# Conformer convolution: rescheduling the provisional channel mean and the first centering passes in the layer-norm preparation

A Trainium2 kernel in Tile, reviewed for correctness before it was run.

## The reference

~~~python
import math
import jax
import jax.numpy as jnp
from jax import lax
import numpy as np
D_MODEL = 1024
BATCH = 1
SEQ = 512
DEPTH = 2
GRID_W = 64
CTX_LEN = 256
N_MIXERS = 4
HEAD_DIM = 64
GQA_HEADS = 16
GQA_KV_HEADS = 4
CONV_WIDTH = 31
DIFF_HEADS = 8
DIFF_V_DIM = 2 * HEAD_DIM
SWA_HEADS = 16
SWA_KV_HEADS = 4
WINDOW = 128
Q_BLOCK = 128
D_FF = 4 * D_MODEL
ROPE_THETA = 10000.0
EPS = 1e-6
NEG_INF = -1e30
kernel_name = 'hybrid_interleaved_dit_prefix_trunk'
def _n_layers_of(m):
    return (DEPTH - m + N_MIXERS - 1) // N_MIXERS
def rms_norm(x, g):
    xf = x.astype(jnp.float32)
    y = xf * lax.rsqrt(jnp.mean(xf * xf, axis=-1, keepdims=True) + EPS)
    return (y * g.astype(jnp.float32)).astype(x.dtype)
def layer_norm(x, g, b):
    xf = x.astype(jnp.float32)
    mu = jnp.mean(xf, axis=-1, keepdims=True)
    var = jnp.mean(jnp.square(xf - mu), axis=-1, keepdims=True)
    y = (xf - mu) * lax.rsqrt(var + EPS)
    return (y * g.astype(jnp.float32) + b.astype(jnp.float32)).astype(x.dtype)
def modulate(x, g, shift, scale):
    return rms_norm(x, g) * (1 + scale) + shift
def rope_2d(rows, dim):
    row = jnp.repeat(jnp.arange(rows, dtype=jnp.float32), GRID_W)
    col = jnp.tile(jnp.arange(GRID_W, dtype=jnp.float32), rows)
    half = dim // 2
    inv = 1.0 / jnp.power(ROPE_THETA, jnp.arange(0, half, 2, dtype=jnp.float32) / half)
    ang = jnp.concatenate([row[:, None] * inv, col[:, None] * inv], axis=-1)
    return jnp.cos(ang), jnp.sin(ang)
def apply_rope(x, cos, sin):
    shp = x.shape
    extra = x.ndim - 3
    tab = (1, cos.shape[0]) + (1,) * extra + (cos.shape[1],)
    c, s = cos.reshape(tab), sin.reshape(tab)
    xf = x.astype(jnp.float32).reshape(shp[:-1] + (shp[-1] // 2, 2))
    x1, x2 = xf[..., 0], xf[..., 1]
    out = jnp.stack([x1 * c - x2 * s, x1 * s + x2 * c], axis=-1).reshape(shp)
    return out.astype(x.dtype)
def _to_blocks(x):
    b, t = x.shape[:2]
    return jnp.moveaxis(x.reshape((b, t // Q_BLOCK, Q_BLOCK) + x.shape[2:]), 1, 0)
def _from_blocks(x):
    x = jnp.moveaxis(x, 0, 1)
    return x.reshape((x.shape[0], x.shape[1] * x.shape[2]) + x.shape[3:])
def gqa_project(h, w_qkv, q_g, k_g, n_heads, n_kv):
    b, t = h.shape[:2]
    q, k, v = jnp.split(h @ w_qkv, [n_heads * HEAD_DIM, (n_heads + n_kv) * HEAD_DIM], axis=-1)
    q = rms_norm(q.reshape(b, t, n_kv, n_heads // n_kv, HEAD_DIM), q_g)
    k = rms_norm(k.reshape(b, t, n_kv, HEAD_DIM), k_g)
    return q, k, v.reshape(b, t, n_kv, HEAD_DIM)
def gqa_scores(q, k):
    return jnp.einsum('bqhgd,bkhd->bhgqk', q, k, preferred_element_type=jnp.float32) / math.sqrt(q.shape[-1])
def gqa_attend(q, k, v):
    p = jax.nn.softmax(gqa_scores(q, k), axis=-1)
    return jnp.einsum('bhgqk,bkhd->bqhgd', p.astype(v.dtype), v)
def mixer_dense_gqa(h, hc, w_qkv, q_g, k_g, w_o, cos, sin, need_ctx):
    b, t = h.shape[:2]
    q, k, v = gqa_project(h, w_qkv, q_g, k_g, GQA_HEADS, GQA_KV_HEADS)
    q, k = apply_rope(q, cos, sin), apply_rope(k, cos, sin)
    qc, kc, vc = gqa_project(hc, w_qkv, q_g, k_g, GQA_HEADS, GQA_KV_HEADS)
    k_all = jnp.concatenate([kc, k], axis=1)
    v_all = jnp.concatenate([vc, v], axis=1)
    o = _from_blocks(lax.map(lambda qb: gqa_attend(qb, k_all, v_all), _to_blocks(q)))
    y = o.reshape(b, t, -1) @ w_o
    yc = gqa_attend(qc, kc, vc).reshape(b, hc.shape[1], -1) @ w_o if need_ctx else None
    return y, yc
def conformer_conv(h, w_pw1, b_pw1, w_dw, b_dw, ln_g, ln_b, w_pw2, b_pw2):
    a, g = jnp.split(h @ w_pw1 + b_pw1, 2, axis=-1)
    u = a * jax.nn.sigmoid(g)
    u = lax.conv_general_dilated(u, w_dw[:, None, :].astype(u.dtype), window_strides=(1,),
                                 padding=[(CONV_WIDTH // 2, CONV_WIDTH // 2)],
                                 dimension_numbers=('NWC', 'WIO', 'NWC'),
                                 feature_group_count=u.shape[-1]) + b_dw
    u = jax.nn.silu(layer_norm(u, ln_g, ln_b))
    return u @ w_pw2 + b_pw2
def mixer_conformer(h, hc, w_pw1, b_pw1, w_dw, b_dw, ln_g, ln_b, w_pw2, b_pw2, need_ctx):
    y = conformer_conv(h, w_pw1, b_pw1, w_dw, b_dw, ln_g, ln_b, w_pw2, b_pw2)
    yc = conformer_conv(hc, w_pw1, b_pw1, w_dw, b_dw, ln_g, ln_b, w_pw2, b_pw2) if need_ctx else None
    return y, yc
def diff_project(h, w_qkv, q_g, k_g):
    b, t = h.shape[:2]
    q, k, v = jnp.split(h @ w_qkv, 3, axis=-1)
    q = rms_norm(q.reshape(b, t, DIFF_HEADS, 2, HEAD_DIM), q_g)
    k = rms_norm(k.reshape(b, t, DIFF_HEADS, 2, HEAD_DIM), k_g)
    return q, k, v.reshape(b, t, DIFF_HEADS, DIFF_V_DIM)
def diff_attend(q, k, v, lam):
    s = jnp.einsum('bqhcd,bkhcd->bchqk', q, k, preferred_element_type=jnp.float32) / math.sqrt(HEAD_DIM)
    p = jax.nn.softmax(s, axis=-1)
    a = p[:, 0] - lam * p[:, 1]
    return jnp.einsum('bhqk,bkhd->bqhd', a.astype(v.dtype), v)
def mixer_diff(h, hc, w_qkv, q_g, k_g, lq1, lk1, lq2, lk2, subln_g, w_o, lam_init, cos, sin, need_ctx):
    b, t = h.shape[:2]
    f32 = jnp.float32
    lam = (jnp.exp(jnp.sum(lq1.astype(f32) * lk1.astype(f32)))
           - jnp.exp(jnp.sum(lq2.astype(f32) * lk2.astype(f32))) + lam_init)
    q, k, v = diff_project(h, w_qkv, q_g, k_g)
    q, k = apply_rope(q, cos, sin), apply_rope(k, cos, sin)
    qc, kc, vc = diff_project(hc, w_qkv, q_g, k_g)
    k_all = jnp.concatenate([kc, k], axis=1)
    v_all = jnp.concatenate([vc, v], axis=1)
    def out(o):
        return (rms_norm(o, subln_g) * (1.0 - lam_init)).reshape(o.shape[0], o.shape[1], -1) @ w_o
    o = _from_blocks(lax.map(lambda qb: diff_attend(qb, k_all, v_all, lam), _to_blocks(q)))
    y = out(o)
    yc = out(diff_attend(qc, kc, vc, lam)) if need_ctx else None
    return y, yc
def mixer_window_gqa(h, hc, w_qkv, q_g, k_g, sink, w_o, cos, sin, need_ctx):
    b, t = h.shape[:2]
    q, k, v = gqa_project(h, w_qkv, q_g, k_g, SWA_HEADS, SWA_KV_HEADS)
    q, k = apply_rope(q, cos, sin), apply_rope(k, cos, sin)
    qc, kc, vc = gqa_project(hc, w_qkv, q_g, k_g, SWA_HEADS, SWA_KV_HEADS)
    sink_logit = sink.astype(jnp.float32).reshape(1, SWA_KV_HEADS, SWA_HEADS // SWA_KV_HEADS, 1, 1)
    span = Q_BLOCK + 2 * WINDOW
    pad = ((0, 0), (WINDOW, WINDOW), (0, 0), (0, 0))
    k_pad, v_pad = jnp.pad(k, pad), jnp.pad(v, pad)
    rel = jnp.arange(span)[None, :] - WINDOW - jnp.arange(Q_BLOCK)[:, None]
    in_band = jnp.abs(rel) <= WINDOW
    n_ctx = kc.shape[1]
    def with_sink(s):
        col = jnp.broadcast_to(sink_logit, s.shape[:-1] + (1,))
        return jax.nn.softmax(jnp.concatenate([s, col], axis=-1), axis=-1)[..., :-1]
    def block(args):
        i, qb = args
        start = i * Q_BLOCK
        kb = lax.dynamic_slice_in_dim(k_pad, start, span, axis=1)
        vb = lax.dynamic_slice_in_dim(v_pad, start, span, axis=1)
        kpos = start - WINDOW + jnp.arange(span)
        valid = in_band & ((kpos >= 0) & (kpos < t))[None, :]
        s = jnp.concatenate([jnp.where(valid, gqa_scores(qb, kb), NEG_INF), gqa_scores(qb, kc)], axis=-1)
        p = with_sink(s).astype(v.dtype)
        return (jnp.einsum('bhgqk,bkhd->bqhgd', p[..., :span], vb)
                + jnp.einsum('bhgqk,bkhd->bqhgd', p[..., span:span + n_ctx], vc))
    o = _from_blocks(lax.map(block, (jnp.arange(t // Q_BLOCK), _to_blocks(q))))
    y = o.reshape(b, t, -1) @ w_o
    yc = None
    if need_ctx:
        pc = with_sink(gqa_scores(qc, kc)).astype(vc.dtype)
        yc = jnp.einsum('bhgqk,bkhd->bqhgd', pc, vc).reshape(b, n_ctx, -1) @ w_o
    return y, yc
def squared_relu_mlp(h, w_up, w_down):
    return jnp.square(jax.nn.relu(h @ w_up)) @ w_down
def setup_inputs(seed: int = 0) -> dict:
    key = jax.random.key(seed)
    ks = iter(jax.random.split(key, 48))
    D = D_MODEL
    def nrm(shape, scale):
        return jax.random.normal(next(ks), shape, jnp.float32) * scale
    def gain(shape):
        return 1.0 + nrm(shape, 0.02)
    nA, nB, nC, nD = (_n_layers_of(m) for m in range(N_MIXERS))
    gqa_w = (GQA_HEADS + 2 * GQA_KV_HEADS) * HEAD_DIM
    swa_w = (SWA_HEADS + 2 * SWA_KV_HEADS) * HEAD_DIM
    return {
        'x': nrm((BATCH, SEQ, D), 1.0),
        'c': nrm((BATCH, D), 1.0),
        'ctx': nrm((BATCH, CTX_LEN, D), 1.0),
        'c_ctx': nrm((D,), 1.0),
        'norm1_g': gain((DEPTH, D)),
        'norm2_g': gain((DEPTH, D)),
        'mod_w': nrm((DEPTH, D, 6 * D), 0.5 * D ** -0.5),
        'mod_b': nrm((DEPTH, 6 * D), 0.02),
        'mlp_up': nrm((DEPTH, D, D_FF), D ** -0.5),
        'mlp_down': nrm((DEPTH, D_FF, D), D_FF ** -0.5),
        'gqa_w_qkv': nrm((nA, D, gqa_w), D ** -0.5),
        'gqa_q_g': gain((nA, HEAD_DIM)),
        'gqa_k_g': gain((nA, HEAD_DIM)),
        'gqa_w_o': nrm((nA, GQA_HEADS * HEAD_DIM, D), (GQA_HEADS * HEAD_DIM) ** -0.5),
        'conv_w_pw1': nrm((nB, D, 2 * D), D ** -0.5),
        'conv_b_pw1': nrm((nB, 2 * D), 0.02),
        'conv_w_dw': nrm((nB, CONV_WIDTH, D), CONV_WIDTH ** -0.5),
        'conv_b_dw': nrm((nB, D), 0.02),
        'conv_ln_g': gain((nB, D)),
        'conv_ln_b': nrm((nB, D), 0.02),
        'conv_w_pw2': nrm((nB, D, D), D ** -0.5),
        'conv_b_pw2': nrm((nB, D), 0.02),
        'diff_w_qkv': nrm((nC, D, 3 * DIFF_HEADS * DIFF_V_DIM), D ** -0.5),
        'diff_q_g': gain((nC, HEAD_DIM)),
        'diff_k_g': gain((nC, HEAD_DIM)),
        'diff_lam_q1': nrm((nC, HEAD_DIM), 0.1),
        'diff_lam_k1': nrm((nC, HEAD_DIM), 0.1),
        'diff_lam_q2': nrm((nC, HEAD_DIM), 0.1),
        'diff_lam_k2': nrm((nC, HEAD_DIM), 0.1),
        'diff_subln_g': gain((nC, DIFF_V_DIM)),
        'diff_w_o': nrm((nC, DIFF_HEADS * DIFF_V_DIM, D), (DIFF_HEADS * DIFF_V_DIM) ** -0.5),
        'swa_w_qkv': nrm((nD, D, swa_w), D ** -0.5),
        'swa_q_g': gain((nD, HEAD_DIM)),
        'swa_k_g': gain((nD, HEAD_DIM)),
        'swa_sink': nrm((nD, SWA_HEADS), 0.5),
        'swa_w_o': nrm((nD, SWA_HEADS * HEAD_DIM, D), (SWA_HEADS * HEAD_DIM) ** -0.5),
    }
def reference(x, c, ctx, c_ctx, norm1_g, norm2_g, mod_w, mod_b, mlp_up, mlp_down,
              gqa_w_qkv, gqa_q_g, gqa_k_g, gqa_w_o,
              conv_w_pw1, conv_b_pw1, conv_w_dw, conv_b_dw, conv_ln_g, conv_ln_b, conv_w_pw2, conv_b_pw2,
              diff_w_qkv, diff_q_g, diff_k_g, diff_lam_q1, diff_lam_k1, diff_lam_q2, diff_lam_k2,
              diff_subln_g, diff_w_o,
              swa_w_qkv, swa_q_g, swa_k_g, swa_sink, swa_w_o):
    rows = x.shape[1] // GRID_W
    cos, sin = rope_2d(rows, HEAD_DIM)
    s_lat = jax.nn.silu(c)
    s_ctx = jax.nn.silu(c_ctx)
    xc = ctx
    for i in range(DEPTH):
        m, j = i % N_MIXERS, i // N_MIXERS
        need_ctx = i < DEPTH - 1
        mod_l = (s_lat @ mod_w[i] + mod_b[i])[:, None, :]
        mod_c = (s_ctx @ mod_w[i] + mod_b[i])[None, None, :]
        sh1, sc1, g1, sh2, sc2, g2 = jnp.split(mod_l, 6, axis=-1)
        csh1, csc1, cg1, csh2, csc2, cg2 = jnp.split(mod_c, 6, axis=-1)
        h = modulate(x, norm1_g[i], sh1, sc1)
        hc = modulate(xc, norm1_g[i], csh1, csc1)
        if m == 0:
            y, yc = mixer_dense_gqa(h, hc, gqa_w_qkv[j], gqa_q_g[j], gqa_k_g[j], gqa_w_o[j], cos, sin, need_ctx)
        elif m == 1:
            y, yc = mixer_conformer(h, hc, conv_w_pw1[j], conv_b_pw1[j], conv_w_dw[j], conv_b_dw[j],
                                    conv_ln_g[j], conv_ln_b[j], conv_w_pw2[j], conv_b_pw2[j], need_ctx)
        elif m == 2:
            lam_init = 0.8 - 0.6 * math.exp(-0.3 * i)
            y, yc = mixer_diff(h, hc, diff_w_qkv[j], diff_q_g[j], diff_k_g[j], diff_lam_q1[j], diff_lam_k1[j],
                               diff_lam_q2[j], diff_lam_k2[j], diff_subln_g[j], diff_w_o[j], lam_init,
                               cos, sin, need_ctx)
        else:
            y, yc = mixer_window_gqa(h, hc, swa_w_qkv[j], swa_q_g[j], swa_k_g[j], swa_sink[j], swa_w_o[j],
                                     cos, sin, need_ctx)
        x = x + g1 * y
        x = x + g2 * squared_relu_mlp(modulate(x, norm2_g[i], sh2, sc2), mlp_up[i], mlp_down[i])
        if need_ctx:
            xc = xc + cg1 * yc
            xc = xc + cg2 * squared_relu_mlp(modulate(xc, norm2_g[i], csh2, csc2), mlp_up[i], mlp_down[i])
    return x
_drawn_inputs = setup_inputs
def setup_inputs(seed=0):
    import zlib
    import numpy as np
    out = dict(_drawn_inputs(seed))
    spreads = {}
    factors = {'ctx': 5.129,
     'norm1_g': 8.0,
     'norm2_g': 4.345,
     'gqa_q_g': 8.0,
     'gqa_k_g': 8.0,
     'conv_b_pw1': 64.0,
     'conv_b_dw': 64.0,
     'conv_ln_g': 64.0,
     'conv_ln_b': 64.0,
     'conv_b_pw2': 64.0}
    for name, (base, spread) in spreads.items():
        noise = np.random.default_rng([zlib.crc32(name.encode()), seed]).standard_normal(out[name].shape)
        drawn = base * np.exp(spread * noise) if base else spread * noise
        out[name] = jnp.asarray(drawn.astype(out[name].dtype))
    for name, factor in factors.items():
        out[name] = (out[name] * factor).astype(out[name].dtype)
    return out
~~~

## The kernel before

This version passed the check below.

Parts that the change does not touch are left out, as marked.

~~~python
from contextlib import ExitStack
import numpy as np
import concourse.bass as bass
import concourse.tile as tile
from concourse import mybir
from concourse._compat import with_exitstack
F32 = mybir.dt.float32
F32R = mybir.dt.float32r
AF = mybir.ActivationFunctionType
ALU = mybir.AluOpType
AX = mybir.AxisListType
PSUM = bass.MemoryType.PSUM
P = 128
D = 1024
NT = D // P
SEQ = 512
CTX = 256
DFF = 4096
HD = 64
NH = 16
NKV = 4
NKEY = CTX + SEQ
NKT = NKEY // P
TAPS = 31
PAD = TAPS // 2
EPS = 1e-6
NPH = 4
NGRP = D * NPH // P
NBLK = 7
SHUF = 2
OFFJ = 6
LASTD = 3
KVCUT = [2, 3, 4]
NU = 16
KP = (0, 3)
QP = (1, 0)
RM = ((1, 1), (1, 1))
SPLIT = (3,)
POOLW = (43, 44)
WOT = ((4, 4, 0), (0, 0, 0))
FULL = [t for t in range(NKT) if t not in SPLIT]
B0 = 1
NCONV = (8, 4)
STOP = False
START = [
# ... lines 46 to 310 left out
SHORT = (0, 1, 2, 4)
# ... lines 312 to 314 left out
ENDS = taps_of([0, 8])
ALL_ENDS = ENDS + taps_of([B0])
PAR = [("cc", 16), ("sel", 2), ("mask", 2), ("mask2", 2), ("b01", 16), ("modb", 96), ("n1g", 16), ("n2g", 16), ("bpw1", 16), ("bdw", 8), ("lng", 8), ("lnb", 8), ("bpw2", 8), ("wend", NT * len(ALL_ENDS))]
POFF = {}
# ... lines 319 to 322 left out
NPAR = _o
HS = [slice(0, 256), slice(256, 512)]
CST = [("ident", P), ("cos", 4 * 32), ("sin", 4 * 32), ("qg", HD), ("kg", HD), ("i32", 32)]
COFF = {}
# ... lines 327 to 330 left out
NCST = _o
@with_exitstack
def trunk(ctx: ExitStack, tc: tile.TileContext, par, cst, xT, cT, modp, modt, wqkv, wo, up, down, pw1, wtoe, pw2, out):
    nc = tc.nc
    pers = ctx.enter_context(tc.tile_pool(name="pers", bufs=1))
    wraw = ctx.enter_context(tc.tile_pool(name="wraw", bufs=2))
    whl = ctx.enter_context(tc.tile_pool(name="whl", bufs=4))
    sm = ctx.enter_context(tc.tile_pool(name="sm", bufs=4))
    tp = ctx.enter_context(tc.tile_pool(name="tp", bufs=1))
    def tmp(n=512, dt=F32):
        return tp.tile([P, n], dt, tag="t", name="t", bufs=6)
    ps = ctx.enter_context(tc.tile_pool(name="ps", bufs=1, space=PSUM))
    rr = [0]
    def mm_bank():
        i = rr[0] % 5
        rr[0] += 1
        if i < 3:
            return ps.tile([P, 512], F32, tag="mm", name="mm", bufs=3)
        return ps.tile([P, 512], F32, tag="pv", name="pv", bufs=2)
    def sn_bank():
        return ps.tile([P, 512], F32, tag="sn", name="sn", bufs=3)
    def ms_bank():
        return ps.tile([P, 512], F32, tag="sn", name="sn", bufs=3)
    par_t = pers.tile([P, NPAR], F32, name="par_t")
# ... lines 355 to 358 left out
    cst_t = pers.tile([P, NCST], F32, name="cst_t")
    ident = cst_t[:, 0:P]
    sel = pcol("sel", 0, 2)[0:4]
    ones = pers.tile([P, P], F32, name="ones")
    nc.vector.memset(ones, 1.0)
    inv_d = pers.tile([P, P], F32, name="inv_d")
    nc.vector.memset(inv_d, 1.0 / D)
    ones_r = pers.tile([P, P], F32R, name="ones_r")
# ... lines 367 to 370 left out
    sil = pers.tile([P, NT, 2], F32, name="sil")
    sil4 = pers.tile([P, NT * 4 + 96], F32R, name="sil4")
# ... lines 373 to 382 left out
    spare = [pers.tile([P, SEQ], F32, tag=f"{n}{j}", name="m2") for j in range(4, NT) for n in ("hh", "hl")]
    extra = [None, ()]
    def split_parts(raw, pos):
# ... lines 386 to 389 left out
        def cast(i):
            hi = pool.tile([P, 1024], F32R, tag="whi", name="whi", bufs=4)
            lo = pool.tile([P, 1024], F32R, tag="wlo", name="wlo", bufs=4)
# ... lines 393 to 405 left out
    def split_pair(raw):
# ... lines 407 to 410 left out
        def cast(i):
            o, n, names = cuts[i]
            hi = extra[0].tile([P, 1024], F32R, tag="whi", name="whi", bufs=4)
            lo = extra[0].tile([P, 1024], F32R, tag="wlo", name="wlo", bufs=4)
# ... lines 415 to 430 left out
    PAIR_ORDER = ("c0", "l0", "a21", "a11", "c1", "l1", "a12", "c2", "l2", "s3", "c3", "l3")
# ... lines 432 to 475 left out
    def w_load():
        raw = wraw.tile([P, 2048], F32, tag="raw", name="raw")
# ... lines 478 to 500 left out
    def rsqrt_small(v, n):
        s = sm.tile([P, 8], F32, tag="s1", name="s1")
        nc.scalar.activation(s[:, :n], v, AF.Ln)
        r0 = sm.tile([P, 8], F32, tag="s2", name="s2")
        nc.scalar.activation(r0[:, :n], s[:, :n], AF.Exp, scale=-0.5)
        t = sm.tile([P, 8], F32, tag="s3", name="s3")
        nc.vector.tensor_tensor(out=t[:, :n], in0=r0[:, :n], in1=r0[:, :n], op=ALU.mult)
        nc.vector.scalar_tensor_tensor(out=t[:, :n], in0=t[:, :n], scalar=-0.5, in1=v, op0=ALU.mult, op1=ALU.mult)
        r = sm.tile([P, 8], F32, tag="s4", name="s4")
        nc.vector.scalar_tensor_tensor(out=r[:, :n], in0=t[:, :n], scalar=1.5, in1=r0[:, :n], op0=ALU.add, op1=ALU.mult)
        return r
    def rstd_bcast(sqs, st, rb):
        nt = sum(q.shape[1] for q in sqs) // P
        i = 0
        for q in sqs:
            for t in range(q.shape[1] // P):
                nc.tensor.matmul(st[:, i:i + 1], lhsT=q[:, t * P:(t + 1) * P], rhs=inv_d[:, 0:1], start=True, stop=True)
                i += 1
        v = sm.tile([P, 8], F32, tag="s0", name="s0")
# ... lines 520 to 522 left out
        nc.vector.tensor_tensor(
            out=dg[:, :nt * P].rearrange("p (t q) -> p t q", t=nt),
            in0=ident.unsqueeze(1).to_broadcast([P, nt, P]),
            in1=r[:, :nt].unsqueeze(2).to_broadcast([P, nt, P]), op=ALU.mult)
        nc.tensor.matmul(rb, lhsT=ones, rhs=dg[:, :nt * P], start=True, stop=True)
    class SqAcc:
        def __init__(self, eng):
            self.t = [None, None]
            self.eng = eng
        def add(self, src, hf):
            s = tmp(256)
            nc.scalar.activation(s, src, AF.Square)
            if self.t[hf] is None:
                self.t[hf] = pers.tile([P, 256], F32, tag="sqa", name="sqa", bufs=4)
# ... lines 537 to 572 left out
    def passes(acc, ahi, alo, bhi, blo, first, last):
        nc.tensor.matmul(acc, lhsT=ahi, rhs=bhi, start=first, stop=False)
        nc.tensor.matmul(acc, lhsT=ahi, rhs=blo, start=False, stop=False)
        nc.tensor.matmul(acc, lhsT=alo, rhs=bhi, start=False, stop=last)
    mcol = pers.tile([P, 12, NT], F32, name="mcol")
    gcol = pers.tile([P, 12, NT], F32, name="gcol")
    modi = {}
    sbc = pers.tile([P, D], F32, name="sbc")
# ... lines 581 to 583 left out
    def mod_fetch():
        if len(mod_raw) + mod_pos[0] < len(mod_units):
            idx, b, i = mod_units[mod_pos[0] + len(mod_raw)]
            raw = wraw.tile([P, 1024], F32, tag="mraw", name="mraw", bufs=2)
# ... lines 588 to 613 left out
    MODV = [(0, 2), (0, 3), (0, 4), (0, 5)] + [(1, v) for v in range(6)]
# ... lines 615 to 629 left out
    def squares_hi(mp, at, key, r):
        ah = mp.tile([P, SEQ], F32R, tag="ah", name="ah", bufs=8)
        al = mp.tile([P, SEQ], F32R, tag="al", name="al", bufs=8)
# ... lines 633 to 645 left out
    def quads(mp, full):
        forms = {n: [mp.tile([P, 4, 256], F32R, name=f"{n}{e}") for e in "hl"] for n in ("t2", "t3", "t4")}
# ... lines 648 to 679 left out
    def product(acc, w, t, first):
        for k in range(4):
            (wh, wl), (bh, bl) = (a[:, k * P:(k + 1) * P] for a in w), t[k]
            for i, (a, b) in enumerate(((wh, bh), (wh, bl), (wl, bh))):
                nc.tensor.matmul(acc, lhsT=a, rhs=b, start=first and k == 0 and i == 0, stop=k == 3 and i == 2,
                                 skip_group_check=not first)
    def mlp(l, v, after):
# ... lines 687 to 689 left out
        with tc.tile_pool(name=f"mlp{l}", bufs=1) as mp:
            at = {}
            start, ups = mlp_pos[l]
            full = None if l == 0 else [mp.tile([P, SEQ], F32, tag="ah" if j % 2 else "al", name="hf", bufs=8) for j in range(NT)]
# ... lines 694 to 718 left out
            dense = [False]
            def d_unit(auto=True):
                g, j = downs.pop(0)
                if j % 4 == 0:
# ... lines 723 to 728 left out
            def up_pair(p):
# ... lines 730 to 747 left out
                x_, y_, z_ = (banks[n][:, hs] for n in "xyz")
                p1u2, p5u3, ca, cb = tmp(), tmp(), tmp(), tmp()
                product(x_, w["a11"], t["b11"], True)
                nc.scalar.copy(p1u2[:, first], x_)
                product(z_, w["a12"], t["b21"], True)
                nc.vector.tensor_tensor(out=ca[:, first], in0=z_, in1=p1u2[:, first], op=ALU.add)
                fill("c0")
                product(y_, w["s1"], t["t1"], True)
                nc.scalar.copy(p5u3[:, first], y_)
                fill("l0", "a21")
# ... lines 758 to 773 left out
                nc.scalar.copy(p5u3[:, second], x_)
                nc.vector.tensor_tensor(out=cb[:, second], in0=p5u3[:, first], in1=p5u3[:, second], op=ALU.add)
                fill("C1")
                down()
                fill("L1")
                product(x_, w["a22"], t["t4"], False)
                nc.scalar.activation(cb[:, first], x_, AF.Relu, scale=-1.0)
                nc.scalar.activation(cb[:, second], cb[:, second], AF.Relu, scale=-1.0)
                ah, al = squares_hi(mp, at, 2 * p + 1, cb)
                fill("c3")
                if p != 14:
                    down(1 if p < 15 else 8)
                squares_lo(al, cb, ah)
                fill("l3")
                mod()
            ET = mybir.EngineType
# ... lines 790 to 840 left out
    with ExitStack() as st0:
        ap = st0.enter_context(tc.tile_pool(name="ap", bufs=1))
# ... lines 843 to 851 left out
        def q4_pair():
            return [ap.tile([P, 1024], F32, tag="q4", name="mraw0", bufs=4) for _ in range(2)]
        mvq = {}
        ab = pers.tile([P, 4, 2, 2, 2], F32, name="ab")
        kv_acc = [mm_bank() for _ in range(3)]
        def pv_bank():
            return ps.tile([P, 512], F32, tag="pv", name="pv", bufs=2)
# ... lines 859 to 862 left out
        col_bank = sn_bank()
        row_bank = ms_bank()
        eps_t = pers.tile([P, 1], F32, name="eps_t")
        nc.vector.memset(eps_t, EPS)
        sel68 = pers.tile([P, 2], F32R, name="sel68")
        nc.scalar.copy(sel68, pcol("mask2", 0, 2))
        sh4 = pers.tile([P, 4 * 4 + 96], F32R, name="sh4")
# ... lines 870 to 874 left out
        def load_c(i):
            t = ap.tile([P, 2 * CTX], F32, tag="u", name="cx", bufs=NU)
# ... lines 877 to 879 left out
        def load_x(j):
            t = ap.tile([P, SEQ], F32, tag="kk", name="x0", bufs=8)
# ... lines 882 to 884 left out
        raw0 = wraw.tile([P, 2048], F32, tag="raw", name="raw")
        early = [whl.tile([P, 1024], F32, tag=tag, name="m1", bufs=4) for tag in ("whi", "wlo")]
# ... lines 887 to 900 left out
        mraw0[0][1] = mod_load(0, 1, [wraw.tile([P, 1024], F32, tag="mraw", name="mraw", bufs=2) for _ in range(2)])
# ... lines 902 to 905 left out
        rinv = {"c": ap.tile([P, CTX], F32, name="rbc_s"), "x": ap.tile([P, SEQ], F32, tag="vt", name="rbx_s")}
        width = {"c": CTX, "x": SEQ}
        hc = [None] * NT
        rcol = pers.tile([P, 8], F32, name="rcol")
        ecol = pers.tile([P, 8], F32, name="ecol")
        for j in range(NT):
            hh.append(pers.tile([P, SEQ], F32R, tag=f"hh{j}", name=f"hh{j}"))
            hl.append(pers.tile([P, SEQ], F32R, tag=f"hl{j}", name=f"hl{j}"))
        engines = {"V": nc.vector, "P": nc.gpsimd}
        tiles, rows, w_hl, tots, msq, lrow, l_r, srow = {}, {}, {}, {}, {}, {}, {}, {}
        def u_tile(name, dt=F32R):
            return ap.tile([P, 512], dt, tag="u", name=name, bufs=NU)
# ... lines 918 to 927 left out
        def mod_mm(b, v, g):
            for q in (2 * g, 2 * g + 1):
                for e in range(2):
                    k = 2 * q + e
                    for i, w in enumerate(tiles[b, v, q]):
                        nc.tensor.matmul(regions[b, v][0:96], lhsT=sil4[:, 4 * k:4 * k + 96], rhs=w[:, e * 256:(e + 1) * 256],
                                         start=k == 0 and i == 0, stop=k == NT - 1 and i == 1)
        def mod_row(b, v):
            rows[b, v] = tmp()[0:4, 0:256]
            nc.scalar.copy(rows[b, v], regions[b, v][0:4])
        def mod_cols(b, v):
            o = 16 + 8 * b + 4 * v
            for i in range(2):
                nc.tensor.matmul(col_bank[:, o + 2 * i:o + 2 * i + 2], lhsT=rows[b, v][:, i * P:(i + 1) * P], rhs=sel,
                                 start=True, stop=True)
        def mod_ab(b, v):
            o = 16 + 8 * b + 4 * v
# ... lines 945 to 954 left out
        def target(k, j):
            if k == "x":
                return hh[j], hl[j]
            if hc[j] is None:
                hc[j] = ap.tile([P, 2, CTX], F32R, tag="u", name="hc", bufs=NU)
# ... lines 960 to 983 left out
        def kv_hi(p):
            w_hl[p] = [whl.tile([P, 1024], F32R, tag=tag, name=tag, bufs=4) for tag in ("whi", "wlo")]
# ... lines 986 to 992 left out
        def kv_add(t, **kw):
            added[t] += 1
            nc.tensor.matmul(kv_acc[t], start=added[t] == 1, stop=added[t] == 3 * NT + 1, **kw)
        def kv_part(b, t):
            if t == len(kv_acc):
# ... lines 998 to 1012 left out
        def mean_mm(k):
            if k == "x":
                nc.tensor.matmul(rbx, lhsT=inv_d, rhs=tots[k], start=True, stop=True)
            else:
                for e in range(2):
                    nc.tensor.matmul(rbc[:, :CTX], lhsT=inv_d, rhs=tots[k][:, e * CTX:(e + 1) * CTX], start=e == 0, stop=e == 1)
        def mean_out(k):
            msq[k] = tmp(width[k])
# ... lines 1021 to 1040 left out
        def sh_mm(b):
            for j in (2 * b, 2 * b + 1):
                for i, w in enumerate(kv_w(j)):
                    nc.tensor.matmul(row_bank[0:96], lhsT=sh4[:, 4 * j:4 * j + 96], rhs=w,
                                     start=j == 0 and i == 0, stop=j == 3 and i == 1)
        def sh_zero():
# ... lines 1047 to 1066 left out
        def stat_mm():
            for t in range(NKT):
                nc.tensor.matmul(col_bank[:, 2 * t:2 * t + 2], lhsT=l_r[t], rhs=sel68[0:68], start=True, stop=True)
        def stat_cols():
            v = sm.tile([P, 8], F32, tag="s0", name="s0")
            c = sm.tile([P, 8], F32, tag="s5", name="s5")
# ... lines 1073 to 1084 left out
        def sil_mm(i):
            tiles["sb", i] = sn_bank()
            nc.tensor.matmul(tiles["sb", i], lhsT=ones, rhs=tiles["dg", i], start=True, stop=True)
        def sil_out(i):
            nc.scalar.copy(sbc[:, i * 512:(i + 1) * 512], tiles["sb", i])
# ... lines 1090 to 1093 left out
        ET = mybir.EngineType
# ... lines 1095 to 1099 left out
        tq = ap.tile([P, 4, 2, HD], F32, name="tq")
        tk = ap.tile([P, 4, 2, HD], F32, name="tk")
# ... lines 1102 to 1115 left out
        vt = ap.tile([P, len(FULL), 6 * HD], F32, tag="vt", name="vt")
        nc.gpsimd.memset(vview(vt)[:, :, :, 1, :], 1.0)
        if SPLIT:
            vh = ap.tile([P, len(SPLIT), 6 * HD], F32R, name="vh")
            vl = ap.tile([P, len(SPLIT), 6 * HD], F32R, name="vl")
# ... lines 1121 to 1123 left out
        for t in range(NKT // 2):
            kt2 = ap.tile([P, 2, NKV, HD], F32, tag="u", name="knat", bufs=NU)
            knat += [kt2[:, 0], kt2[:, 1]]
        qnat = [ap.tile([P, NH * HD], F32, tag="q4", name="qnat", bufs=4).rearrange("p (h d) -> p h d", d=HD) for t in range(4)]
        k1 = [ap.tile([P, NKEY], F32R, tag="kk", name=f"k1_{i}", bufs=8) for i in range(NKV)]
        k2 = [ap.tile([P, NKEY], F32R, tag="kk", name=f"k2_{i}", bufs=8) for i in range(NKV)]
        def head_rstd(acc, nh, t):
            s = tmp()
            nc.scalar.activation(s[:, :nh * HD], acc[:, :nh * HD], AF.Square)
            ss = sm.tile([P, 8], F32, tag="s0", name="s0")
# ... lines 1134 to 1153 left out
        def qkv_gemm(acc, hi_of, lo_of, ws):
            for half in range(2):
                for kk in range(4):
                    k = half * 4 + kk
                    w1, w2 = ws[half](kk * 512, 512)
                    nc.tensor.matmul(acc, lhsT=hi_of(k), rhs=w1, start=k == 0, stop=False)
                    nc.tensor.matmul(acc, lhsT=hi_of(k), rhs=w2, start=False, stop=False)
                    nc.tensor.matmul(acc, lhsT=lo_of(k), rhs=w1, start=False, stop=k == NT - 1)
        for t in range(NKT):
            acc = kv_acc[t]
# ... lines 1164 to 1179 left out
        def k_prep():
            for pr in range(2):
                for b in range(2):
                    tps = sn_bank()
                    for t in range(3):
                        nc.tensor.transpose(out=tps[:, t * P:(t + 1) * P],
                                            in_=knat[b * 3 + t][:, 2 * pr:2 * pr + 2, :].rearrange("p h d -> p (h d)"),
                                            identity=ident)
# ... lines 1188 to 1201 left out
        def q_prep(pr):
            tps = ms_bank()
            for tt in range(4):
                nc.tensor.transpose(out=tps[:, tt * P:(tt + 1) * P],
                                    in_=qnat[tt][:, 2 * pr:2 * pr + 2, :].rearrange("p h d -> p (h d)"),
                                    identity=ident)
            qt[pr] = ap.tile([P, SEQ], F32, tag="u", name="qt", bufs=NU)
            nc.scalar.copy(qt[pr], tps)
        def q_copy(pr, e):
            q1 = ap.tile([P, SEQ], F32R, tag="u", name="q1", bufs=NU)
            q2 = ap.tile([P, SEQ], F32R, tag="u", name="q2", bufs=NU)
# ... lines 1213 to 1217 left out
        def row_max(h, tt):
            q1, _ = qs[h]
            kv = h // 4
            if tt == 0:
                nmx[h] = sm.tile([P, 4, 2], F32, tag="nm", name="nm")
            for b in range(2):
                sn = sn_bank()
                nc.tensor.matmul(sn[:, :384], lhsT=q1[:, tt * P:(tt + 1) * P], rhs=k1[kv][:, b * 384:(b + 1) * 384],
                                 start=True, stop=True)
                nc.vector.tensor_reduce(out=nmx[h][:, tt, b:b + 1], in_=sn[:, :384], op=ALU.max, axis=AX.X)
        def max_diag(h):
            nm = sm.tile([P, 4], F32, tag="nn", name="nn")
            nc.vector.tensor_reduce(out=nm, in_=nmx.pop(h), op=ALU.max, axis=AX.X, negate=True)
            dg = tmp(512, F32R)
            nc.vector.tensor_tensor(
# ... lines 1233 to 1235 left out
        def max_row(h, dg):
            mb = ms_bank()
            nc.tensor.matmul(mb, lhsT=ones_r, rhs=dg, start=True, stop=True)
            nc.scalar.copy(qs[h][1][HD:HD + 1], mb[HD:HD + 1])
        for c in range(2):
# ... lines 1241 to 1259 left out
        def scores(h, t):
            q1, q2 = qs[h]
            kv = h // 4
            s = ps.tile([P, 512], F32, tag="mm", name="mm", bufs=3)
            nc.tensor.matmul(s, lhsT=k1[kv][:, t * P:(t + 1) * P], rhs=q1, start=True, stop=False)
            nc.tensor.matmul(s, lhsT=k2[kv][0:HD + 1, t * P:(t + 1) * P], rhs=q2[0:HD + 1], start=False, stop=True)
            p_ = ap.tile([P, SEQ], F32, tag="u", name="pp", bufs=NU)
            nc.scalar.activation(p_, s, AF.Exp, scale=1.0 / 8.0)
            if t not in SPLIT:
                return p_, None
            hl_ = whl.tile([P, 1024], F32R, tag="whi" if SPLIT.index(t) % 2 else "wlo", name="phl")
# ... lines 1271 to 1275 left out
        def weigh(h, t, pv, p_, hl_):
            kv = h // 4
            i = (kv // 2 * 3 + kv % 2) * HD
            if hl_ is None:
                f = FULL.index(t)
                nc.tensor.matmul(pv, lhsT=vt[:, f, i:i + P], rhs=p_, start=t == 0, stop=t == NKT - 1)
            else:
                f = SPLIT.index(t)
# ... lines 1284 to 1288 left out
        def finish(g, h, pv):
            qs.pop(h)
            e = h % 2
            if e == 0:
                opair[0] = [ap.tile([P, SEQ], F32, tag="u", name=n, bufs=NU) for n in ("dn", "ou")]
# ... lines 1294 to 1298 left out
            if e == 1:
                j = h // 2
                rd = ap.tile([P, SEQ], F32, tag="u", name="rd", bufs=NU)
# ... lines 1302 to 1319 left out
        with tc.manual_schedule(engines={mybir.EngineType.PE, mybir.EngineType.Activation, mybir.EngineType.DVE}):
            for g in range(NH * NKT + 3):
                h, t = divmod(g, NKT)
                if h < NH:
                    if t == 0:
                        pvs[h] = ps.tile([P, 512], F32, tag="pv", name="pv", bufs=2)
# ... lines 1326 to 1347 left out
                    with tc.issue_after(last_scale.ins):
                        mod_run(2 if h % 4 == 0 and h < 12 else 1 if h < 13 else 0, mparts)
                if g == NH * NKT - 12:
                    w_prefetch(1)
        with tc.issue_after(fin[0].ins):
            for i in range(2):
                l, v = MODV[i]
                nc.vector.tensor_reduce(out=mcol[:, mod_slot(l, v)],
                                        in_=mparts[:, i * 128:(i + 1) * 128].rearrange("p (n q) -> p n q", q=16),
                                        op=ALU.add, axis=AX.X)
                mod_final(l, v)
    def proj_residual(l, v, after):
        sq = SqAcc(nc.vector)
        for half in range(2):
            def evac(i, hf, acc):
                j = half * 4 + i
                hs = HS[hf]
                nc.vector.scalar_tensor_tensor(out=x[j][:, hs], in0=acc, scalar=col(l, v, j), in1=x[j][:, hs],
                                               op0=ALU.mult, op1=ALU.add)
                sq.add(x[j][:, hs], hf)
            pair_gemm(evac, (lambda hf: after(sq, hf)) if half else None, WOT[half] if l == 0 else (0, 0, 0))
    def norm_mlp(l, full):
        return lambda sq, hf: norm_half(sq, hf, lambda j: acol(l, 4, j), lambda j: col(l, 3, j), full)
    def norm_conv(sq, hf):
        norm_half(sq, hf, lambda j: acol(1, 1, j), lambda j: col(1, 0, j))
    xp = ctx.enter_context(tc.tile_pool(name="xp", bufs=1))
    x = [xp.tile([P, SEQ], F32, name=f"x{j}") for j in range(NT)]
    for j in range(NT):
        nc.sync.dma_start(x[j], xT[:, j])
    rr[0] += 2
    mlp(0, 2, norm_conv)
    mod_run(80)
    with ExitStack() as st1:
        cp = st1.enter_context(tc.tile_pool(name="cp", bufs=1))
        act_set("sigmoid_and_others")
        gb = sm.tile([P, 8], F32, tag="gb", name="gb", bufs=1)
        nc.vector.tensor_tensor(out=gb, in0=mcol[:, mod_slot(1, 2)], in1=pcol("bpw2", 0, 8), op=ALU.mult)
        wt = cp.tile([P, NGRP, NBLK * NPH], F32, name="wt")
        nc.sync.dma_start(wt, wtoe)
        z = []
        us, ugs = [], []
        zsum = cp.tile([P, SEQ], F32, name="zsum")
        cb = cp.tile([P, SEQ], F32, name="cb")
        qs = cp.tile([P, SEQ], F32, name="qs")
        ds_ = cp.tile([P, SEQ], F32, name="ds_")
        inv_h = cp.tile([P, P], F32, name="inv_h")
        nc.gpsimd.memset(inv_h, 2.0 / D)
        i32 = cst_t[:, COFF["i32"][0]:COFF["i32"][0] + 32]
        def end_taps(j, dst):
            src = ugs[j].rearrange("p (s i) -> p s i", s=NPH)
            dst = dst.rearrange("p (s i) -> p s i", s=NPH)
            for n, (k, d, sh) in enumerate(ALL_ENDS if j in SHORT else ENDS):
                so = slice(max(0, -d), NPH - max(0, d))
                si = slice(so.start + d, so.stop + d)
                io = slice(max(0, -sh), P - max(0, sh))
                ii = slice(io.start + sh, io.stop + sh)
                nc.vector.scalar_tensor_tensor(out=dst[:, so, io], in0=src[:, si, ii], scalar=pcol("wend", j * len(ALL_ENDS) + n),
                                               in1=dst[:, so, io], op0=ALU.mult, op1=ALU.add)
        def conv(j):
            u = us[j]
            cv = ps.tile([P, 512], F32, tag="pv", name="pv", bufs=2)
            last = j == NT - 1
            cvs = [cv] * NPH
            if last:
                cvs[LASTD:] = [mm_bank()] * (NPH - LASTD)
            zj = cp.tile([P, SEQ], F32, name=f"z{j}")
            off = None
            if j >= OFFJ:
                off = cp.tile([P, SEQ], F32, tag="off", name="off", bufs=2)
                nc.vector.tensor_scalar(out=off, in0=cb, scalar1=-1.0, scalar2=None, op0=ALU.mult)
                end_taps(j, off)
            for gq in range(4):
                tz = cp.tile([P, NBLK, P], F32, tag="tz", name="tz", bufs=5)
                b0 = 1 if j in SHORT else 0
                nc.vector.tensor_tensor(
                    out=tz[:, b0:].rearrange("p b (s c) -> p (b s) c", s=NPH),
                    in0=i32.unsqueeze(1).to_broadcast([P, (NBLK - b0) * NPH, 32]),
                    in1=wt[:, j * 4 + gq, b0 * NPH:].unsqueeze(2).to_broadcast([P, (NBLK - b0) * NPH, 32]), op=ALU.mult)
                for b in range(b0, NBLK):
                    nc.tensor.matmul(cvs[gq][:, gq * P:(gq + 1) * P], lhsT=tz[:, b], rhs=u[:, gq, b + B0:b + B0 + P],
                                     start=b == b0, stop=b == NBLK - 1)
            z.append(zj)
            for s in range(NPH):
                for gq in range(4):
                    ch = slice(gq * 32, (gq + 1) * 32)
                    dst, src = zj[ch, s * P:(s + 1) * P], cvs[gq][s * 32:(s + 1) * 32, gq * P:(gq + 1) * P]
                    if last and gq < LASTD:
                        nc.vector.scalar_tensor_tensor(out=dst, in0=src, scalar=pcol("bdw", j)[ch],
                                                       in1=off[ch, s * P:(s + 1) * P], op0=ALU.add, op1=ALU.add)
                    else:
                        nc.scalar.activation(dst, src, AF.Identity, bias=pcol("bdw", j)[ch])
                if last and s % 2:
                    center(j, s // 2, off)
            if off is None:
                end_taps(j, zj)
            if j < 4:
                if j == 0:
                    nc.gpsimd.tensor_copy(zsum, zj)
                else:
                    nc.gpsimd.tensor_tensor(out=zsum, in0=zsum, in1=zj, op=ALU.add)
                if j == 3:
                    m = ms_bank()
                    nc.tensor.matmul(m, lhsT=inv_h, rhs=zsum, start=True, stop=True)
                    nc.scalar.copy(cb, m)
                    for i in range(8):
                        center(i // 2, i % 2)
            elif not last:
                for hf in range(2):
                    center(j, hf, off)
        def center(j, hf, off=None):
            hs = HS[hf]
            if off is None:
                nc.vector.tensor_tensor(out=z[j][:, hs], in0=z[j][:, hs], in1=cb[:, hs], op=ALU.subtract)
            else:
                ch = slice(LASTD * 32 if j == NT - 1 else 0, P)
                nc.vector.tensor_tensor(out=z[j][ch, hs], in0=z[j][ch, hs], in1=off[ch, hs], op=ALU.add)
            s = tmp(256)
            nc.scalar.activation(s, z[j][:, hs], AF.Square)
            if j == 0:
                nc.vector.tensor_copy(qs[:, hs], s)
                nc.vector.tensor_copy(ds_[:, hs], z[j][:, hs])
            else:
                nc.vector.tensor_tensor(out=ds_[:, hs], in0=ds_[:, hs], in1=z[j][:, hs], op=ALU.add)
                nc.vector.tensor_tensor(out=qs[:, hs], in0=qs[:, hs], in1=s, op=ALU.add)
        for j in range(NT):
            if j == 0:
                accs4 = pair_gemm(None, None)
            if j < 2:
                accs = accs4[2 * j:2 * j + 2]
            else:
                w = w_next()
                accs = [mm_bank() for _ in range(2)]
                for k in range(NT):
                    for m in range(2):
                        passes(accs[m], *w(k * 256 + m * P, P), hh[k], hl[k], k == 0, k == NT - 1)
            sg = tmp()
            nc.scalar.activation(sg, accs[1], AF.Sigmoid, bias=pcol("bpw1", 8 + j))
            u = cp.tile([P, 4, P + 8], F32, tag="u", name="u", bufs=3)
            nc.gpsimd.memset(u[:, :, 0:4], 0.0)
            nc.gpsimd.memset(u[:, :, P + 4:], 0.0)
            ug = cp.tile([P, SEQ], F32, tag="ug", name="ug", bufs=3)
            nc.vector.scalar_tensor_tensor(out=ug, in0=accs[0], scalar=pcol("bpw1", j), in1=sg, op0=ALU.add, op1=ALU.mult)
            ugs.append(ug)
            for gq in range(4):
                for s in range(NPH):
                    dst, src = u[s * 32:(s + 1) * 32, gq, 4:P + 4], ug[gq * 32:(gq + 1) * 32, s * P:(s + 1) * P]
                    if gq < SHUF:
                        nc.scalar.copy(dst, src)
                    else:
                        nc.gpsimd.tensor_copy(dst, src)
            us.append(u)
            nc.scalar.activation(x[j], x[j], AF.Identity, bias=gb[:, j:j + 1])
            if j:
                conv(j - 1)
        act_set("natural_log_exp_and_others")
        conv(NT - 1)
        md, eq = sn_bank(), sn_bank()
        rs = [None, None]
        for hf in range(2):
            hs = HS[hf]
            nc.tensor.matmul(md[:, hs], lhsT=inv_d, rhs=ds_[:, hs], start=True, stop=True)
            nc.tensor.matmul(eq[:, hs], lhsT=inv_d, rhs=qs[:, hs], start=True, stop=True)
            m2 = tmp(256)
            nc.scalar.activation(m2, md[:, hs], AF.Square)
            var = cp.tile([P, 256], F32, name=f"var{hf}")
            nc.vector.scalar_tensor_tensor(out=var, in0=eq[:, hs], scalar=EPS, in1=m2, op0=ALU.add, op1=ALU.subtract)
            r0 = cp.tile([P, 256], F32, name=f"r0_{hf}")
            nc.scalar.activation(r0, var, AF.Ln)
            nc.scalar.activation(r0, r0, AF.Exp, scale=-0.5)
            rs[hf] = (var, r0)
        act_set("silu_and_others")
        for hf in range(2):
            hs = HS[hf]
            var, r0 = rs[hf]
            t = tmp(256)
            nc.vector.tensor_tensor(out=t, in0=r0, in1=r0, op=ALU.mult)
            nc.vector.tensor_tensor(out=t, in0=t, in1=var, op=ALU.mult)
            nc.vector.scalar_tensor_tensor(out=r0, in0=t, scalar=-3.0, in1=r0, op0=ALU.add, op1=ALU.mult)
            for j in range(NT):
                n = z[j][:, hs]
                nc.vector.tensor_tensor(out=n, in0=n, in1=md[:, hs], op=ALU.subtract)
                nc.vector.scalar_tensor_tensor(out=n, in0=n, scalar=-0.5, in1=r0, op0=ALU.mult, op1=ALU.mult)
                v = tmp(256)
                nc.scalar.activation(v, n, AF.Silu, bias=pcol("lnb", j), scale=pcol("lng", j))
                nc.scalar.copy(hh[j][:, hs], v)
                nc.gpsimd.tensor_tensor(out=hl[j][:, hs], in0=v, in1=hh[j][:, hs].bitcast(F32), op=ALU.subtract)
        act_set("natural_log_exp_and_others")
    mlp(1, 2, None)
def _layout(inp):
    f = np.float32
    a = {k: np.asarray(v) for k, v in inp.items()}
    def cols(v):
        return np.ascontiguousarray(v.reshape(-1, P).T)
    par = np.zeros((P, NPAR), f)
    def put(name, v):
        o, w = POFF[name]
        par[:, o:o + w] = v
    cc = np.stack([a["c"].reshape(NT, P), a["c_ctx"].reshape(NT, P)], axis=2)
    put("cc", cc.transpose(1, 0, 2).reshape(P, 16))
    b01 = a["mod_b"][0][:2 * D].reshape(2, 4, 2, P)[::-1]
    put("b01", b01.transpose(3, 1, 0, 2).reshape(P, 16))
    put("modb", cols(a["mod_b"]))
    put("n1g", cols(a["norm1_g"]))
    put("n2g", cols(a["norm2_g"]))
    put("bpw1", cols(a["conv_b_pw1"]))
    put("bdw", cols(a["conv_b_dw"]))
    put("lng", cols(a["conv_ln_g"]))
    put("lnb", cols(a["conv_ln_b"]))
    put("bpw2", cols(a["conv_b_pw2"]))
    perm = np.concatenate([np.arange(0, HD, 2), np.arange(1, HD, 2)])
    cst = np.zeros((P, NCST), f)
    cst[:, :P] = np.eye(P, dtype=f)
    par[:4, POFF["sel"][0]:POFF["sel"][0] + 2] = np.tile(np.eye(2, dtype=f), (2, 1))
    for o in (0, 64):
        par[o:o + 2, POFF["mask2"][0]:POFF["mask2"][0] + 2] = 1
    for o in (0, 32, 64):
        par[o:o + 4, POFF["mask"][0]:POFF["mask"][0] + 2] = np.tile(np.eye(2, dtype=f), (2, 1))
    rows = SEQ // 64
    row = np.repeat(np.arange(rows, dtype=f), 64)
    col = np.tile(np.arange(64, dtype=f), rows)
    inv = (f(1.0) / np.power(f(10000.0), np.arange(0, 32, 2, dtype=f) / f(32))).astype(f)
    ang = np.concatenate([row[:, None] * inv, col[:, None] * inv], axis=-1).astype(f)
    for n, t in (("cos", np.cos(ang)), ("sin", np.sin(ang))):
        o, w = COFF[n]
        cst[:, o:o + w] = t.astype(f).reshape(P, 128)
    for n, k in (("qg", "gqa_q_g"), ("kg", "gqa_k_g")):
        o, w = COFF[n]
        cst[:, o:o + w] = a[k][0][perm][None, :]
    def fm(v):
        return np.ascontiguousarray(v.T.reshape(NT, P, -1).transpose(1, 0, 2))
    def ktile(w, n):
        kt = w.shape[0] // P
        return w.reshape(kt, P, -1, n).transpose(2, 1, 0, 3).reshape(-1, P, kt * n)
    mw = a["mod_w"]
    sh = ktile(mw[0][:, 0:D], 256)
    sc = ktile(mw[0][:, D:2 * D], 256)
    modp = np.ascontiguousarray(np.stack([sc, sh], axis=1).reshape(8, P, 2048))
    mv = [(0, 2), (0, 3), (0, 4), (0, 5)] + [(1, v) for v in range(6)]
    modt = np.stack([mw[l][:, v * D:(v + 1) * D].T.reshape(4, 2, P, D).transpose(0, 2, 1, 3).reshape(4, P, 2048)
                     for l, v in mv])
    hperm = np.concatenate([h * HD + perm for h in range(NH + NKV)] + [np.arange((NH + NKV) * HD, (NH + 2 * NKV) * HD)])
    wq = a["gqa_w_qkv"][0][:, hperm]
    wqkv = wq.reshape(2, 4, P, 3, 512).transpose(3, 0, 2, 1, 4).reshape(3, 2, P, 2048)
    upw = np.stack([ktile(a["mlp_up"][l], 256) for l in range(2)])
    quad = a["mlp_up"].reshape(2, 2, 4, P, 16, 2, P)
    for l, n in enumerate(NCONV):
        for i, (half, m) in enumerate(((1, 0), (0, 0), (0, 1), (1, 1))):
            upw[l, n:, :, i * 512:(i + 1) * 512] = quad[l, half, :, :, n:, m].transpose(2, 1, 0, 3).reshape(16 - n, P, 512)
    dn = a["mlp_down"].reshape(2, 8, 4, P, 2, 512).transpose(0, 1, 4, 3, 2, 5).reshape(2, 8, 2, P, 2048)
    w1 = a["conv_w_pw1"][0].reshape(NT, P, 2, NT, P).transpose(3, 1, 0, 2, 4).reshape(NT, P, 2048)
    cst[:, COFF["i32"][0]:] = np.tile(np.eye(32, dtype=f), (NPH, 1))
    wd = a["conv_w_dw"][0]
    wt = np.zeros((NPH, 32, NGRP, NBLK, NPH), f)
# ... lines 1601 to 1615 left out
_ORDER = ["par", "cst", "xT", "cT", "modp", "modt", "wqkv", "wo", "up", "down", "pw1", "wtoe", "pw2"]
def kernel(**inputs):
# ... lines 1618 to 1622 left out
    for name in _ORDER:
        v = lay[name]
        arrays[f"in_{name}_dram"] = v
        args.append(nc.dram_tensor(f"in_{name}_dram", v.shape, mybir.dt.from_np(v.dtype), kind="ExternalInput").ap())
    args.append(nc.dram_tensor("out_0_dram", (P, NT, SEQ), F32, kind="ExternalOutput").ap())
# ... lines 1628 to 1633 left out
~~~

## The change

The layer norm after the depthwise convolution subtracts a provisional mean, `cb`, taken from the first four channel tiles, and accumulates `ds_` and `qs` from the centered tiles. The change takes the `inv_h` matmul, its copy into `cb` and the eight `center` calls for tiles 0 to 3 out of `conv`. It issues them once in the outer channel loop at `j == OFFJ + 1`, just before the first convolution that folds `-cb` into its `off` tile. The aim is that PE and ScalarE do not wait on the GpSimd `zsum` chain in the middle of the pw1 GEMMs.

~~~diff
--- before.py
+++ after.py
@@ -1444,14 +1444,8 @@
                 if j == 0:
                     nc.gpsimd.tensor_copy(zsum, zj)
                 else:
                     nc.gpsimd.tensor_tensor(out=zsum, in0=zsum, in1=zj, op=ALU.add)
-                if j == 3:
-                    m = ms_bank()
-                    nc.tensor.matmul(m, lhsT=inv_h, rhs=zsum, start=True, stop=True)
-                    nc.scalar.copy(cb, m)
-                    for i in range(8):
-                        center(i // 2, i % 2)
             elif not last:
                 for hf in range(2):
                     center(j, hf, off)
         def center(j, hf, off=None):
@@ -1496,8 +1490,14 @@
                     else:
                         nc.gpsimd.tensor_copy(dst, src)
             us.append(u)
             nc.scalar.activation(x[j], x[j], AF.Identity, bias=gb[:, j:j + 1])
+            if j == OFFJ + 1:
+                m = ms_bank()
+                nc.tensor.matmul(m, lhsT=inv_h, rhs=zsum, start=True, stop=True)
+                nc.scalar.copy(cb, m)
+                for i in range(8):
+                    center(i // 2, i % 2)
             if j:
                 conv(j - 1)
         act_set("natural_log_exp_and_others")
         conv(NT - 1)
~~~

## The check

The check is the build for the chip, then a run in the instruction-level simulator with its race detector on. The run must end, and the outputs must be finite and agree with the reference within bounds. The ways it can end:

A. it passes
B. a data race: two accesses to the same memory (SBUF, PSUM or DRAM) that nothing orders, a PSUM bank conflict among them
C. a semaphore race: a wait that different increments can meet, or an increment or clear that is not ordered with a wait and can change what the wait sees
D. deadlock or hang: instructions wait on each other for ever, whether the build finds the cycle, the simulator stops, or the run times out
E. NaN or inf turns up in an output or on the way
F. wrong values: finite, but they differ from the reference by more than the check allows
G. a read of memory that was never written or still holds another tile's data, or an access out of bounds
H. the build refuses the kernel: no space, an operand or instruction that the hardware rules do not allow, or a check of the builder such as low-precision accumulation
I. the chip stops the program with an error

## The review, before the run

The change moves the only write of `cb` and also the initialisation of `qs` and `ds_`. The question is whether every reader still comes later in program order, because Tile derives its dependencies from that order.

**Order of calls.** The loop runs `conv(j - 1)` in trip `j`, and `conv(NT - 1)` follows the loop. With `OFFJ = 6`, the new block fires in trip 7, just before `conv(6)`. By then `conv(0)` to `conv(5)` have all been issued.

**Readers of `cb`.**
- `conv(6)` and `conv(7)` read it through `nc.vector.tensor_scalar(out=off, in0=cb, ...)`. Both follow the new block, so they are safe.
- `center(0..3)` is called inside the new block after `nc.scalar.copy(cb, m)`, so it is safe.
- `conv(4)` runs in trip 5 and `conv(5)` in trip 6. For these tiles `j < 4` is false and `last` is false, so `elif not last:` calls `center(j, hf, off)` for both halves.
- `off` is created only under `if j >= OFFJ`, so it is `None` for tiles 4 and 5. `center` then takes `in0=z[j][:, hs], in1=cb[:, hs], op=ALU.subtract`.

So four calls, `center(4, 0)`, `center(4, 1)`, `center(5, 0)` and `center(5, 1)`, read `cb` before anything has written it. In the old code the write came in `conv(3)`, trip 4, one trip ahead of the first of them. No semaphore can repair this: Tile sees the later `nc.scalar.copy(cb, m)` as a write after those reads and holds it back behind them.

**Readers of `qs` and `ds_`.** Their first write is the `tensor_copy` pair under `if j == 0` in `center`. Now `center(4, 0)` runs first and takes the `else` branch, `in0=ds_[:, hs], in1=z[j][:, hs]`, with `ds_` and `qs` both unwritten. Even with harmless contents, `center(0, hf)` in trip 7 would overwrite both accumulators. Tiles 4 and 5 would then be missing from the mean and the second moment, 256 of 1024 channels.

**What the bytes hold.** `cb`, `qs` and `ds_` are tiles of `cp`, a pool opened after the `ap` pool and layer 0's MLP pool have closed. Their space has most likely held earlier tiles. The simulator refuses a read of bytes that still belong to an earlier tile, and never-written bytes are NaN. The earliest bad access is the VectorE subtract in `center(4, 0)`. If such reads were not refused, NaN or stale finite data would flow on. A tile takes its slot at its first write, so a build-time complaint or a scheduling cycle is also conceivable.

**Checked and found safe.**
- `zsum` is written on GpSimd in `conv(0)` to `conv(3)`, and its matmul in trip 7 comes after. No later tile modifies it.
- `z0` to `z3` have their own names, so delaying their centering reuses no slot. `end_taps(j, zj)` on them finishes in their own `conv`.
- `zsum` reads the uncentered `z` before the delayed subtraction, and Tile orders that write after the read.
- PSUM: `ms_bank()` takes one `sn` slot of three. The conv trips use the `mm` and `pv` tags, and `md` and `eq` take `sn` slots only after the loop.
- The matmul `m` has `start=True, stop=True`, writes 512 fp32 columns, which is one bank, and is evacuated at once.
- `tmp(256)` for the squares rotates through six slots, and each square is consumed in the same `center` call.
- The `off` path for tiles 6 and 7, including `center(j, s // 2, off)` for the last tile, is unchanged.
- The `u`, `ug` and `tz` ring lifetimes are unchanged.

The place that deserves the least trust is `center(4, 0)` from `conv(4)` in trip 5, which reads `cb`, `ds_` and `qs` two trips before their first writes.

Chances: A 2%, B 2%, C 0%, D 6%, E 12%, F 4%, G 69%, H 4%, I 1%.

Forecast: G.

## The result

The version read memory that it had not written, or went out of bounds.

~~~text
RuntimeError: Attempt to read data for sbuf tensor cb_7150 (id: 1185) accessed memory that's potentially conflicting with
  - whi_6506 (line 413, id: 1096)
~~~

## The repair

A later version passed the same check. Against the failing version:

~~~diff
--- before.py
+++ after.py
@@ -1485,19 +1485,19 @@
             for gq in range(4):
                 for s in range(NPH):
                     dst, src = u[s * 32:(s + 1) * 32, gq, 4:P + 4], ug[gq * 32:(gq + 1) * 32, s * P:(s + 1) * P]
                     if gq < SHUF:
                         nc.scalar.copy(dst, src)
                     else:
                         nc.gpsimd.tensor_copy(dst, src)
             us.append(u)
             nc.scalar.activation(x[j], x[j], AF.Identity, bias=gb[:, j:j + 1])
-            if j == OFFJ + 1:
+            if j == 5:
                 m = ms_bank()
                 nc.tensor.matmul(m, lhsT=inv_h, rhs=zsum, start=True, stop=True)
                 nc.scalar.copy(cb, m)
                 for i in range(8):
                     center(i // 2, i % 2)
             if j:
                 conv(j - 1)
         act_set("natural_log_exp_and_others")
         conv(NT - 1)
~~~

## Why

**The fault.** The change moves the only write of `cb`, and the first writes of `qs` and `ds_`, to a point after some of their readers. The new guard is `if j == OFFJ + 1:`, and `OFFJ = 6`, so the block runs in trip 7 of the channel loop, just before `conv(6)`. That is early enough for the readers that fold `cb` into `off`, which exist only under `if j >= OFFJ`. It is too late for tiles 4 and 5.

**Counting the trips.** Trip `j` calls `conv(j - 1)`.

- Trip 4 calls `conv(3)`, which makes the last addition to `zsum`. Before the change it also wrote `cb`, and its `center(0, hf)` calls initialised `qs` and `ds_`.
- Trip 5 calls `conv(4)` and trip 6 calls `conv(5)`. For both, `j < 4` and `last` are false, so `elif not last:` calls `center(j, hf, off)` for two halves.
- `off` is `None` for these two tiles, so `center` executes `in0=z[j][:, hs], in1=cb[:, hs], op=ALU.subtract`.
- Trip 7 reaches `nc.scalar.copy(cb, m)`, two trips after the first of these reads.

Tile derives its waits from the order of the code. The copy is therefore a later write that follows the four subtracts, and no semaphore makes the subtracts wait for it.

**How the message arises.** In code order the first instruction to read `cb` is the subtract of `center(4, 0)`. Nothing has been written into `cb` by then, and its bytes still count as those of `whi_6506`. Line 413 is `hi = extra[0].tile([P, 1024], F32R, tag="whi", name="whi", bufs=4)` in `split_pair`. The simulator refuses a read of bytes that belong to an earlier tile, and reports `cb_7150` against that `whi` tile.

**A second fault behind the first.** `center(4, 0)` also takes the `else` branch and adds into `ds_` and `qs` before they hold anything. In trip 7, `center(0, hf)` then overwrites both with `tensor_copy`. Tiles 4 and 5, which are 256 of 1024 channels, would drop out of the sums behind `md` and `eq`. The run stopped before this could show.

**The repair.** One line changes: `if j == OFFJ + 1:` becomes `if j == 5:`. The block now stands just before `conv(4)`, so `cb`, `qs` and `ds_` are all written before `center(4, 0)` in code order, and Tile orders the rest. This cures both faults. It does not merely silence the check, since each reader now has its producer in front of it.

Trip 5 is the only trip that works at this place. In trip 4 the block would precede `conv(3)`. `zsum` would then lack tile 3, and `center(3, ...)` would index `z[3]` before `z.append(zj)` has supplied it (not run). The matmul, the copy and the eight `center` calls are the same in both versions and needed no change.

**What is not settled.** The message does not name the reading instruction. Of the four subtracts that precede the write, `center(4, 0)` is first only by code order. What `extra[0]` is bound to at that point stands in lines left out. The output also does not show how `cb` had an address before its first write.

## On a chip

By the code, it would do harm on a chip. Tiles 4 and 5 would be shifted by whatever bytes `cb` held, and the later `tensor_copy` into `qs` and `ds_` would discard their contribution to the layer-norm sums, giving wrong values. No chip run is shown, and the size of the error is not known.

## The review in hindsight

The review was right. The deciding step was to list the readers of `cb` trip by trip instead of accepting the guard: "`off` is created only under `if j >= OFFJ`, so it is `None` for tiles 4 and 5", which left four `center` calls in trips 5 and 6 reading `cb` before the trip 7 write.

It also saw that the initialisation hidden in `if j == 0` of `center` had moved with the block, and that a harmless stale read would still lose tiles 4 and 5 from the sums.

It chose the letter by noting that `cp` opens after earlier pools have closed. Its bytes would then most likely belong to old tiles and be refused, before any NaN could spread. The message, which names an earlier `whi` tile, agrees. Nothing in the run contradicts a step of the review.

## What to carry to other kernels

When a producer is moved later in a loop, list every reader of each buffer it writes, and count the trip of the first reader against the trip of the write. A guard derived from one class of consumer, here the tiles from `OFFJ` on, says nothing about the others. Count first-trip initialisation of accumulators as part of what moves. Under Tile the waits follow code order, so a read placed before its only write is not held back, and the simulator may report it against an unrelated earlier tile.
